# A change to a kernel

A Trainium2 kernel in Tile. Each change is traced through the code before it is run; then its result is given, and at the end why.

## The inputs

From the reference program:

~~~python
D_MODEL = 1024
BATCH = 1
SEQ = 1024
DEPTH = 1
CHUNK = 64
Q_BLOCK = 128
HEAD_DIM = 64
MIX_WIDTH = D_MODEL
A_WIDTH = MIX_WIDTH // 2
B_WIDTH = MIX_WIDTH - A_WIDTH
A_HEADS = A_WIDTH // HEAD_DIM
B_HEADS = B_WIDTH // HEAD_DIM
KV_LATENT = 128
IDX_HEADS = 4
IDX_DIM = 32
TOPK_MAX = 256
NUM_BUCKETS = 32
MAX_DISTANCE = 128
ROPE_BASE = 10000.0
RMS_EPS = 1e-6
GN_EPS = 1e-5
FFN_HIDDEN = ((-(-(8 * D_MODEL) // 3) + 255) // 256) * 256
IN_SIZES = [A_WIDTH, KV_LATENT, IDX_HEADS * IDX_DIM, IDX_DIM, IDX_HEADS,
            B_WIDTH, B_WIDTH, B_WIDTH, B_WIDTH]
IN_WIDTH = sum(IN_SIZES)
IN_OFFSETS = [int(o) for o in np.cumsum(IN_SIZES)[:-1]]
kernel_name = "hybrid_dsa_retention_chunk_causal"
_drawn_inputs = setup_inputs
def setup_inputs(seed: int = 0) -> dict:
    key = jax.random.key(seed)
    ks = jax.random.split(key, 20)
    f32 = jnp.float32
    def nrm(k, shape, fan_in):
        return jax.random.normal(k, shape, f32) * fan_in ** -0.5
    def gain(k, shape):
        return 1.0 + 0.02 * jax.random.normal(k, shape, f32)
    return {
        "x": jax.random.normal(ks[0], (BATCH, SEQ, D_MODEL), f32),
        "norm1_w": gain(ks[1], (DEPTH, D_MODEL)),
        "w_in": nrm(ks[2], (DEPTH, D_MODEL, IN_WIDTH), D_MODEL),
        "q_norm_w": gain(ks[3], (DEPTH, HEAD_DIM)),
        "k_norm_w": gain(ks[4], (DEPTH, HEAD_DIM)),
        "kv_norm_w": gain(ks[5], (DEPTH, KV_LATENT)),
        "w_uk": nrm(ks[6], (DEPTH, KV_LATENT, HEAD_DIM), KV_LATENT),
        "w_uv": nrm(ks[7], (DEPTH, KV_LATENT, HEAD_DIM), KV_LATENT),
        "rel_bias": 0.1 * jax.random.normal(ks[8], (NUM_BUCKETS, A_HEADS), f32),
        "ret_gn_w": gain(ks[9], (DEPTH, B_WIDTH)),
        "ret_gn_b": 0.02 * jax.random.normal(ks[10], (DEPTH, B_WIDTH), f32),
        "w_out": nrm(ks[11], (DEPTH, MIX_WIDTH, D_MODEL), MIX_WIDTH),
        "norm2_w": gain(ks[12], (DEPTH, D_MODEL)),
        "w_gate": nrm(ks[13], (DEPTH, D_MODEL, FFN_HIDDEN), D_MODEL),
        "w_up": nrm(ks[14], (DEPTH, D_MODEL, FFN_HIDDEN), D_MODEL),
        "w_down": nrm(ks[15], (DEPTH, FFN_HIDDEN, D_MODEL), FFN_HIDDEN),
    }
def setup_inputs(seed=0):
    import zlib
    import numpy as np
    out = dict(_drawn_inputs(seed))
    spreads = {}
    factors = {'q_norm_w': 8.0,
     'k_norm_w': 8.0,
     'kv_norm_w': 8.0,
     'rel_bias': 8.0,
     'ret_gn_w': 31.586,
     'ret_gn_b': 29.857,
     'norm2_w': 13.065}
    for name, (base, spread) in spreads.items():
        noise = np.random.default_rng([zlib.crc32(name.encode()), seed]).standard_normal(out[name].shape)
        drawn = base * np.exp(spread * noise) if base else spread * noise
        out[name] = __import__('jax').numpy.asarray(drawn.astype(out[name].dtype))
    for name, factor in factors.items():
        out[name] = (out[name] * factor).astype(out[name].dtype)
    return out
~~~

## The kernel

This version passes the check below. Parts that the changes do not touch are left out, as marked.

~~~python
import numpy as np
import concourse.bass as bass
import concourse.tile as tile
from concourse import mybir
F32 = mybir.dt.float32
F32R = mybir.dt.float32r
BF16 = mybir.dt.bfloat16
U32 = mybir.dt.uint32
AF = mybir.ActivationFunctionType
OP = mybir.AluOpType
AX = mybir.AxisListType
PSUM = bass.MemoryType.PSUM
S, D = 1024, 1024
NB = 8
KT = 8
H = 8
DH = 64
TOPK = 256
FFN = 2816
NH = FFN // 128
RMS_EPS = 1e-6
GN_EPS = 1e-5
C_Q, C_C, C_QB, C_KB, C_VB, C_GB = 0, 512, 804, 1316, 1828, 2340
NEG = -1.0e30
BIG = 3.0e38
SUB = 2
# ... lines 27 to 46 left out
    bits = np.tile((np.uint32(1) << np.arange(32, dtype=np.uint32))[None, :], (128, 1))
    eye = np.eye(128, dtype=f)
# ... lines 49 to 65 left out
def extent(v):
    lo = v.offset % v.ap[0][0] if v.ap[0][0] else 0
# ... lines 68 to 81 left out
class Thread:
    def __init__(self, limit, lanes, gate):
        self.limit, self.lanes, self.gate, self.queue, self.active = limit, lanes, gate, [], []
    def fill(self):
        while self.queue and len(self.active) < self.lanes:
            self.active.append(self.queue.pop(0))
        return self.active
class Layer:
    def __init__(self, tc, a, out, stack):
        self.tc, self.nc, self.a, self.out = tc, Engines(self, tc.nc), a, out
        self.clock = {"tensor": 0.0}
        self.busy = {"vector": [], "scalar": [], "gpsimd": []}
        self.issued_at, self.at, self.floor, self.issued = 0.0, 0.0, 0.0, 0
        self.written, self.touched, self.rings = {}, {}, {}
        self.x = a["x"][0]
        self.w_in, self.w_out = a["w_in"][0], a["w_out"][0]
# ... lines 98 to 103 stand in the diff
        ring.append(t[:].tensor.name)
        if len(ring) > bufs:
            self.written[ring[-1]] = [(0, 1 << 30, self.touched.get(ring[-1 - bufs], 0.0), "")]
        return t
    def pd(self, n=512):
        return self.new(self.ps, [128, 512], F32, "d", self.nd)[:, :n]
    def pt(self, n=512):
# ... lines 111 to 122 stand in the diff
        return self.new(self.per, [128, n], dt, tag, bufs)
    def first_loads(self):
        nc, a = self.nc, self.a
        self.half = self.sb([128, 16], tag="half")
        nc.vector.memset(self.half, -0.5)
        nc.scalar.activation(self.small(2, "ss2")[:, 0:1], self.half[:, 0:1], AF.Square)
        self.x_load(0, (nc.sync, nc.sync))
        self.n1 = self.sb([128, KT], tag="n1")
        nc.sync.dma_start(self.n1, a["n1"])
        warm = self.junk()
        nc.vector.memset(warm, 0.0)
        p = self.pd()
        for _ in range(WARM):
            nc.tensor.matmul(p, warm[:, :128], warm[:, :512], start=True, stop=True)
        self.x_load(1, (nc.scalar, nc.scalar))
# ... lines 138 to 147 left out
        self.eye = self.sb([128, 128], tag="eye")
# ... lines 149 to 163 left out
    def constants2(self):
        nc, a = self.nc, self.a
        self.cos = self.st([128, NB, 32], tag="cos")
        self.sin = self.st([128, NB, 32], tag="sin")
        nc.scalar.dma_start(self.cos, a["cos"])
        nc.scalar.dma_start(self.sin, a["sin"])
        self.causal = self.st([128, 128], tag="causal")
        nc.scalar.dma_start(self.causal, a["causal"])
        self.gnw = self.st([128, 512], tag="gnw")
        self.gnb = self.st([128, 512], tag="gnb")
        nc.scalar.dma_start(self.gnw, a["ret_gn_w"].to_broadcast([128, 512]))
        nc.scalar.dma_start(self.gnb, a["ret_gn_b"].to_broadcast([128, 512]))
# ... lines 176 to 190 stand in the diff
            nc.vector.tensor_tensor(bias[:, h:h + 4], bias[:, h:h + 4], far[:, h:h + 4, None].to_broadcast([128, 4, 256]),
                                    op=OP.subtract)
            if h == 4:
                nc.vector.memset(bias[0:64, :, 192:256], NEG)
                self.bias = bias
            yield
    def rsqrt(self, out, ssum, eps, more=None):
        nc = self.nc
        w = ssum.shape[1]
        t = self.small(16, "rq")[:, :w]
        if more is None:
            nc.vector.tensor_scalar(t, ssum, eps, None, op0=OP.add)
        else:
            nc.vector.tensor_scalar(t, ssum, more, eps, op0=OP.add, op1=OP.add)
        nc.gpsimd.tensor_tensor(out, t, self.half[:, :w], op=OP.pow)
    def wpair(self):
        return (self.sb([128, 2336], F32R, tag="whi", bufs=2), self.sb([128, 2336], F32R, tag="wlo", bufs=2))
    def chunk(self, parts, n):
        step = 4 if n <= 256 else 2
# ... lines 210 to 214 left out
    def pieces(self, loads, step, n, rows):
        nc = self.nc
        first, self.warm = not self.warm, True
        hi, lo = self.wpair()
        hi = hi[:, :rows * n].rearrange("p (k n) -> p k n", n=n)
        lo = lo[:, :rows * n].rearrange("p (k n) -> p k n", n=n)
        def fill():
            late = None
            for i, parts in enumerate(loads):
                if late:
# ... lines 225 to 231 stand in the diff
                    o += w
                ks = slice(i * step, i * step + step)
                sub = step // SUB if step % SUB == 0 else step
                for k0 in range(0, step, sub):
                    ks = slice(i * step + k0, i * step + k0 + sub)
                    if late:
                        late()
                    if first and i == 0:
                        nc.vector.tensor_copy(hi[:, ks, :], raw[:, k0:k0 + sub, :])
                    else:
                        nc.scalar.activation(hi[:, ks, :], raw[:, k0:k0 + sub, :], AF.Copy)
                    late = lambda ks=ks, raw=raw, k0=k0: nc.vector.tensor_tensor(
                        lo[:, ks, :], raw[:, k0:k0 + sub, :], hi[:, ks, :].bitcast(F32), op=OP.subtract)
# ... lines 245 to 250 stand in the diff
        hi = self.Thi[:, ks, slot, :]
        self.nc.scalar.activation(hi, v, AF.Copy)
        self.nc.vector.tensor_tensor(self.Tlo[:, ks, slot, :], v, hi.bitcast(F32), op=OP.subtract)
    def transpose_in(self, src, slot, g, scale=None):
        nc = self.nc
        p = self.pt()
# ... lines 257 to 262 left out
    def scale_in(self, p, slot, g, scale):
        nc = self.nc
        for k in range(4):
            kk = 4 * g + k
            nc.scalar.activation(self.Thi[:, kk, slot, :], p[:, k * 128:k * 128 + 128], AF.Identity,
                                 scale=scale[:, kk:kk + 1])
        for k in range(4):
            kk = 4 * g + k
            nc.vector.scalar_tensor_tensor(self.Tlo[:, kk, slot, :], p[:, k * 128:k * 128 + 128],
# ... lines 272 to 278 stand in the diff
            self.at = self.clock["tensor"] + 4.0
            self.go("root", self.x_weigh(b))
    def x_weigh(self, b):
        for g in range(2):
            x = self.xr[b][g].rearrange("p (k n) -> p k n", n=128)
            self.nc.vector.tensor_tensor(x, x, self.n1[:, 4 * g:4 * g + 4, None].to_broadcast([128, 4, 128]), op=OP.mult)
# ... lines 285 to 287 left out
    def x_block(self, b):
        nc = self.nc
        self.until(lambda: b < 4 or b in self.weighed, "root")
        for g in range(2):
            if b < 4:
                self.scale_in(self.xr[b][g], b, g, self.n1)
            else:
                self.split_in(self.xr[b][g], b % 4, g)
        if 4 <= b < NB - 2:
            self.x_load(b + 2, (nc.scalar, nc.scalar))
    def x_stats(self, b):
        nc = self.nc
        x = [self.ma[2 * (b % 2) + s] for s in range(2)]
        for s in range(2):
            nc.sync.dma_start(x[s], self.x[b * 128:(b + 1) * 128, 512 * s:512 * s + 512])
        yield
        ss = self.small(2, "ss2")
        for s in range(2):
            nc.scalar.activation(self.waste(512), x[s], AF.Square, scale=D ** -0.5, accum_out=ss[:, s:s + 1])
        self.rsqrt(self.rstd[:, b:b + 1], ss[:, 0:1], RMS_EPS, ss[:, 1:2])
        self.rooted.add(b)
        yield
        nc.vector.tensor_scalar(self.rsh[:, b:b + 1], self.rstd[:, b:b + 1], 0.5, None, op0=OP.mult)
        nc.vector.tensor_scalar(self.sqk[:, b, :], self.sqk[:, b, :], self.rstd[:, b:b + 1], None, op0=OP.mult)
        self.scaled.add(b)
        yield
    def stats(self, b):
        job = self.x_stats(b)
        self.at = self.clock["tensor"]
        next(job)
        self.go("root", job)
    def token_major(self, p, slot, w):
        nc = self.nc
        hi, lo = w
        for k in range(KT):
# ... lines 323 to 325 left out
            self.tick()
    def post_idx(self, b, p):
        nc = self.nc
        self.until(lambda: b in self.rooted and self.keyed >= b - 2, "root", "key")
        self.until(lambda: b < 6 or b - 4 in self.scored, "key", "sel")
        ci = self.st([128, 292], tag="ci", bufs=2)
# ... lines 332 to 338 stand in the diff
        nc = self.nc
        ss = self.small(2, "ssc")
        rc = self.small(2, "rc")
        nc.scalar.activation(self.waste(128), ci[:, :128], AF.Square, accum_out=ss[:, 0:1])
        self.rsqrt(rc[:, 0:1], ss[:, 0:1], 128 * RMS_EPS)
        pc = self.pt(128)
        nc.tensor.transpose(pc, ci[:, 0:128], self.eye)
        ct = self.st([128, 128], tag="ct", bufs=2)
        nc.scalar.activation(ct, pc, AF.Identity, scale=self.kvw)
# ... lines 348 to 351 left out
        nc.scalar.activation(kv, pk, AF.Identity, scale=rc[:, 0:1])
# ... lines 353 to 370 left out
        nc.scalar.activation(self.ikT[:, c], ptr[:, 128:256], AF.Copy)
        nc.vector.tensor_tensor(self.ikT[64:128, c], ptr[64:128, 128:256], self.ikT[64:128, c].bitcast(F32),
                                op=OP.subtract)
        self.keyed = b
        yield
    def post_q(self, b, c, p):
# ... lines 377 to 383 stand in the diff
        nc.scalar.activation(sq, q, AF.Square)
        ss = self.small(4, "ssq")
        nc.vector.tensor_reduce(ss, sq.rearrange("p (h d) -> p h d", d=DH), axis=AX.X, op=OP.add)
        self.rsqrt(self.rq[:, b, 4 * c:4 * c + 4], ss, DH * RMS_EPS)
        self.qready.add((b, c))
    def post_qk(self, b, pr, p):
# ... lines 390 to 392 left out
        for u in range(4):
            col = (0 if u < 2 else 8) + 2 * pr + (u % 2)
            nc.scalar.activation(z[:, u * 64:u * 64 + 64], p[:, u * 64:u * 64 + 64], AF.Identity,
                                 scale=self.sqk[:, b, col:col + 1])
        z4 = z.rearrange("p (u s d) -> p u s d", s=2, d=32)
        t = self.st([128, 256], tag="t1", bufs=2)
        t4 = t.rearrange("p (u s d) -> p u s d", s=2, d=32)
# ... lines 400 to 418 left out
        nc.scalar.activation(sg, p, AF.Tanh, scale=self.rsh[:, b:b + 1])
# ... lines 420 to 422 left out
        while (b, c) not in self.normed:
# ... lines 424 to 428 left out
    def retention(self, i, b, pr, r, v):
# ... lines 430 to 447 left out
        py = self.pt(256)
        st = self.state[:, pr, :]
# ... lines 450 to 462 left out
            self.mb[b] = self.mtile("mb", b)
# ... lines 464 to 485 left out
        nc.vector.tensor_tensor(yf, yf, self.gnw[:, c], op=OP.mult)
        nc.vector.tensor_tensor(yf, yf, self.gnb[:, c], op=OP.add)
        self.normed.add((b, pr // 2))
        yield
    def scores(self, b):
        nc = self.nc
# ... lines 492 to 498 stand in the diff
        self.scored.add(b)
# ... lines 500 to 520 stand in the diff
                    nc.vector.tensor_scalar(s, rl, self.iw[:, b, 0:1], 0.0, op0=OP.mult, op1=OP.add)
                else:
                    nc.vector.scalar_tensor_tensor(s, rl, self.iw[:, b, h:h + 1], s, op0=OP.mult, op1=OP.add)
                yield
        nc.vector.memset(sc[0:64, n - 64:n], -BIG)
    def topk(self, bs):
# ... lines 527 to 535 left out
        for i, b in enumerate(bs):
            junk = self.junk()
            n = (b + 1) * 128
            nc.vector.tensor_scalar(junk[:, :n], self.sc[b], 0.0, 0.0, op0=OP.is_ge, op1=OP.add,
                                    accum_out=cnt[:, i:i + 1])
# ... lines 541 to 546 left out
        for bit in range(30, -1, -1):
            for i, b in enumerate(bs):
                nc.scalar.activation(self.junk()[:, :(b + 1) * 128], self.sc[b], AF.Sign, bias=cd[:, i:i + 1].bitcast(F32),
                                     accum_out=cnt[:, i:i + 1])
# ... lines 551 to 563 left out
        for i, b in enumerate(bs):
            nc.vector.tensor_scalar(self.junk()[:, :(b + 1) * 128], self.sc[b], t[:, i:i + 1], 0.0, op0=OP.is_gt, op1=OP.add,
                                    accum_out=cnt[:, i:i + 1])
# ... lines 567 to 569 left out
        for i, b in enumerate(bs):
# ... lines 571 to 583 left out
            nc.vector.tensor_scalar(self.sc[b], c, -NEG, NEG, op0=OP.mult, op1=OP.add)
            yield
    def attention(self, b):
        nc = self.nc
        n = (b + 1) * 128
        near = min(n, 256)
# ... lines 590 to 596 stand in the diff
        nc.vector.tensor_tensor(qd.rearrange("p (h d) -> p h d", d=DH), self.q[b].rearrange("p (h d) -> p h d", d=DH),
                                self.rq[:, b, :, None].to_broadcast([128, H, DH]), op=OP.mult)
        yield
        p = self.pt()
        for hp in range(H // 2):
            nc.tensor.transpose(p[:, hp * 128:hp * 128 + 128], qd[:, hp * 128:hp * 128 + 128], self.eye)
        pv = p.rearrange("p (h n) -> p h n", n=128)
        dst = qT.rearrange("p (h s n) -> p h s n", s=2, n=128)
        half = [slice(64 * s, 64 * s + 64) for s in range(2)]
        for s in range(2):
            nc.scalar.activation(dst[half[s], :, s, :], pv[half[s]], AF.Identity, scale=self.qw[half[s]])
        for s in range(2):
            nc.vector.scalar_tensor_tensor(dst[half[1 - s], :, s, :], pv[half[s]], self.qw[half[s]],
                                           dst[half[s], :, s, :].bitcast(F32), op0=OP.mult, op1=OP.subtract)
        yield
        self.qused.add(b)
        nm = self.small(16, "nm", bufs=2)
        sums = self.small(8, "sums", bufs=2)
        last = None
# ... lines 616 to 622 stand in the diff
            for s in range(2):
                h = 2 * hp + s
                pl = self.new(self.ps, [128, self.lmax], F32, "l", 1)[:, :n]
                for c0 in range(0, n, 512):
                    w = min(512, n - c0)
                    for i, kk in enumerate((self.kkhi, self.kklo)):
# ... lines 629 to 645 left out
            todo = None
            for j0 in range(0, b + 1, 2):
                nj = min(2, b + 1 - j0)
                p = self.pt(nj * 256)
                for j in range(nj):
# ... lines 651 to 658 stand in the diff
                    self.pv(b, pa, *todo)
                todo = (j0, nj, ph, plo)
                self.busyL = j0 + nj <= b
                yield
            self.pv(b, pa, *todo)
# ... lines 664 to 670 stand in the diff
        p = self.pt()
        for hp in range(H // 2):
            nc.tensor.transpose(p[:, hp * 128:hp * 128 + 128], wide[:, hp * 128:hp * 128 + 128], self.eye)
        nc.vector.tensor_tensor(self.ma[b], self.ma[b], p, op=OP.mult)
        yield
        self.done.add(b)
# ... lines 677 to 683 stand in the diff
            c = slice(128 * hp, 128 * hp + 128)
            nc.vector.tensor_tensor(self.ma[b][low, c], pa[low, 0:128], t[low], op=OP.add)
            nc.vector.tensor_tensor(self.ma[b][high, c], pa[high, 128:256], t[high], op=OP.add)
        return add
    def pv(self, b, pa, j0, nj, ph, plo):
# ... lines 689 to 692 left out
    def select(self, bs):
        for b in bs:
            while b >= 4 and b - 2 not in self.done:
                yield
            yield from self.scores(b)
        yield from self.topk(bs)
        self.selected.update(bs)
    def charge(self, name, op, args, kw):
# ... lines 701 to 709 left out
        elif name in ("scalar", "sync"):
# ... lines 711 to 718 left out
        for v in aps:
            lo, hi = extent(v)
# ... lines 721 to 731 left out
        self.at = max(self.at, end)
# ... lines 733 to 754 left out
    def go(self, name, gen):
        self.threads[name].queue.append([gen, self.at])
    def step(self, th, job):
        n = self.issued
        back, self.at = self.at, job[1]
# ... lines 760 to 763 left out
    def tick(self):
        for th in self.threads.values():
            more = True
            while more:
                more = False
                for job in list(th.fill()):
                    now = self.clock["tensor"]
                    if job[1] + th.gate <= now and self.backlog() <= th.limit and self.step(th, job):
                        more = True
# ... lines 773 to 777 left out
    def drain(self, *names):
        idle = lambda: not any(self.threads[n].queue or self.threads[n].active for n in names)
        self.until(idle, *(names if names == ("w",) else self.threads))
    def evacuate(self):
        self.at = self.clock["tensor"]
    def plan(self):
        gu = lambda j: lambda: self.chunk([(self.w_gate, 128 * j, 128), (self.w_up, 128 * j, 128)], 256)
        col = lambda parts, n: lambda: self.chunk(parts, n)
        row = lambda r, g, c: lambda: self.chunk_rows(self.w_down, 128 * r, g, 512 * c)
        for half in range(2):
            for kind, parts, n in self.in_plan(half):
                yield col(parts, n)
        for half in range(2):
# ... lines 791 to 798 stand in the diff
        if self.wnext is None:
            self.wnext, fill = next(self.wplan)()
            self.go("w", fill)
        self.drain("w")
        w = self.wnext
        f = next(self.wplan, None)
        if f:
            self.wnext, fill = f()
            self.at = self.clock["tensor"]
            self.go("w", fill)
        return w
    def in_plan(self, half):
        kinds = {"q": C_Q, "v": C_VB, "g": C_GB}
        plan = [("idx", [(self.w_in, C_C, 292)], 292)]
        for kind, i in PLAN[half]:
            if kind == "qk":
                parts = [(self.w_in, C_QB + 128 * i, 128), (self.w_in, C_KB + 128 * i, 128)]
            else:
                parts = [(self.w_in, kinds[kind] + 256 * i, 256)]
            plan.append(((kind, i), parts, 256))
        return plan
    def in_proj(self, half, hook, start):
        bs = [4 * half + i for i in range(4)]
        plan = self.in_plan(half)
        for i, (kind, _, n) in enumerate(plan):
# ... lines 824 to 852 left out
                    self.post_g(b, kind[1], p)
            if i in start:
                start[i]()
    def out_prep(self, b):
# ... lines 857 to 868 stand in the diff
            for b in bs:
                p = self.pd(256)
                self.token_major(p, b % 4, w)
                xs = self.x1[b][c // 2][:, 256 * (c % 2):256 * (c % 2) + 256]
# ... lines 873 to 880 stand in the diff
        nc = self.nc
        x1 = self.x1[b]
        ss = self.small(2, "ss2")
        rs = self.small(1, "rs2", bufs=2)
        for s in range(2):
            nc.scalar.activation(self.waste(512), x1[s], AF.Square, accum_out=ss[:, s:s + 1])
        self.rsqrt(rs, ss[:, 0:1], D * RMS_EPS, ss[:, 1:2])
# ... lines 888 to 894 stand in the diff
            hh = self.st([128, 4, 512], F32R, tag="hh", bufs=1)
            hl = self.st([128, 4, 512], F32R, tag="hl", bufs=1)
            for j in range(g):
                hi, lo = self.weights()
                ps = [self.pd(), self.pd()]
# ... lines 900 to 911 left out
                th = self.st([128, 512], tag="th")
                nc.scalar.activation(th, ps[0], AF.Tanh, scale=0.5)
                nc.vector.scalar_tensor_tensor(th, th, 1.0, ps[0], op0=OP.add, op1=OP.mult)
                nc.vector.tensor_tensor(th, th, ps[1], op=OP.mult)
                nc.scalar.activation(hh[:, j, :], th, AF.Copy, scale=0.5)
# ... lines 917 to 941 stand in the diff
        self.Tlo = self.sb([128, KT, 4, 128], F32R, tag="Tlo")
        self.rstd = self.sb([128, NB], tag="rstd")
# ... lines 944 to 953 stand in the diff
        self.groups = [(0, 4), (4, 4), (8, 4), (12, 4), (16, 4), (20, 2)]
        self.made = self.kept = self.gates = self.gated = 0
        self.normed, self.qready, self.qused, self.scored = set(), set(), set(), set()
# ... lines 957 to 1004 stand in the diff
def build(tc, a, out):
    from contextlib import ExitStack
    with ExitStack() as stack:
        Layer(tc, a, out, stack).run()
# ... lines 1009 to 1024 left out
~~~

## The check

Each version is built for the chip and then run in the instruction-level simulator with its race detector on. The run must end, and the outputs must be finite and agree with the reference within bounds. A version can fail by a data race, a semaphore race, a deadlock, NaN or inf, wrong values, a read of memory that it has not written, or a refusal by the build. The simulator fills memory that was never written with NaN and refuses most reads of bytes that still belong to an earlier tile. Tile gives a tile its slot at its first write; tiles of one tag take their slots in the order in which the code first writes them, while other ready work may be reordered; a deadlock over slots is found when the kernel is built.

## Change 1, to the kernel above

~~~diff
--- before.py
+++ after.py
@@ -98,6 +98,7 @@
         self.w_gate, self.w_up, self.w_down = a["w_gate"][0], a["w_up"][0], a["w_down"][0]
         pool = lambda n, **k: stack.enter_context(tc.tile_pool(name=n, **k))
         self.per = pool("per", bufs=1)
+        self.early = None
     def new(self, pool, shape, dt, tag, bufs):
         t = pool.tile(shape, dt, tag=tag, name=tag, bufs=bufs)
         ring = self.rings.setdefault(tag, [])
@@ -111,12 +112,14 @@
         return self.new(self.ps, [128, 512], F32, "t", self.nt)[:, :n]
     def sb(self, shape, dt=F32, tag=None, bufs=1):
         return self.new(self.per, shape, dt, tag, bufs)
+    def at_(self, shape, dt=F32, tag=None, bufs=1):
+        return self.new(self.early, shape, dt, tag, bufs)
     def st(self, shape, dt=F32, tag=None, bufs=1):
         return self.new(self.stage, shape, dt, tag, bufs)
     def L(self, n):
         return self.st([128, self.lmax], tag="L", bufs=2)[:, :n]
     def junk(self):
-        return self.sb([128, 1024], BF16, tag="junk")
+        return self.at_([128, 1024], BF16, tag="junk")
     def waste(self, n):
         return self.sb([128, 512], BF16, tag="waste")[:, :n]
     def small(self, n, tag, dt=F32, bufs=4):
@@ -176,15 +179,15 @@
         self.n2 = self.sb([128, KT], tag="n2")
         nc.scalar.dma_start(self.n2, a["norm2_w"].rearrange("o (k p) -> p (o k)", p=128))
         nc.vector.tensor_scalar(self.n2, self.n2, D ** 0.5, None, op0=OP.mult)
-        self.bits = self.sb([128, 32], U32, tag="bits")
+        self.bits = self.at_([128, 32], U32, tag="bits")
         nc.scalar.dma_start(self.bits, a["bits"])
         self.big = self.sb([128, 1], tag="big")
         nc.vector.memset(self.big, BIG)
     def bias_tables(self):
         nc, a = self.nc, self.a
-        far = self.sb([128, 8], tag="far")
+        far = self.at_([128, 8], tag="far")
         nc.scalar.dma_start(far, a["rel_bias"][15:16, :].to_broadcast([128, 8]))
-        bias = self.sb([128, H, 256], tag="bias")
+        bias = self.at_([128, H, 256], tag="bias")
         nc.scalar.dma_start(bias, a["near"])
         yield
         for h in (0, 4):
@@ -225,7 +228,7 @@
                     late()
                     late = None
                 tag, bufs = ("sc", 2) if first and i == 3 else ("wraw", 3)
-                raw = self.sb([128, 1024], tag=tag, bufs=bufs)[:, :step * n].rearrange("p (k n) -> p k n", n=n)
+                raw = (self.at_ if tag == "sc" else self.sb)([128, 1024], tag=tag, bufs=bufs)[:, :step * n].rearrange("p (k n) -> p k n", n=n)
                 o = 0
                 for src, w in parts:
                     nc.sync.dma_start(raw[:, :, o:o + w], src.rearrange("(k p) n -> p k n", p=128))
@@ -245,6 +248,54 @@
                     yield
             late()
         return (hi, lo), fill()
+    def quad(self, pr, n):
+        got = self.quads.setdefault(pr, [])
+        while len(got) < n and pr < NH // 2:
+            r, c = divmod(len(got), 2)
+            q = self.st([128, 2, 4, 128], tag="quad", bufs=6)
+            for u, w in enumerate((self.w_gate, self.w_up)):
+                self.nc.sync.dma_start(q[:, u], w[512 * c:512 * c + 512, 256 * pr + 128 * r:256 * pr + 128 * r + 128]
+                                       .rearrange("(k p) n -> p k n", p=128))
+            got.append(q)
+        return got
+    def factor(self, pr, m):
+        nc = self.nc
+        q = self.quad(pr, 4)
+        if m == 0:
+            self.quad(pr + 1, 2)
+        new = lambda: self.st([128, 2, 4, 128], tag="S", bufs=2)
+        add = lambda out, a, b, op: nc.vector.tensor_tensor(out, a, b, op=op)
+        if m == 2:
+            self.s1, self.s2 = new(), new()
+            add(self.s1, q[2], q[3], OP.add)
+            add(self.s2, self.s1, q[0], OP.subtract)
+            return self.s2
+        if m == 3:
+            return self.s1
+        if m == 4:
+            s3 = new()
+            add(s3, q[0], q[2], OP.subtract)
+            return s3
+        if m == 5:
+            add(self.s2, q[1], self.s2, OP.subtract)
+            return self.s2
+        return q[{0: 0, 1: 1, 6: 3}[m]]
+    def chunk_parts(self, items):
+        nc = self.nc
+        hi, lo = [t[:, :1024 * len(items)].rearrange("p (i u k n) -> p i u k n", u=2, k=4, n=128) for t in self.wpair()]
+        def fill():
+            late = None
+            for i, (pr, m) in enumerate(items):
+                if late:
+                    late()
+                src = self.factor(pr, m)
+                nc.scalar.activation(hi[:, i], src, AF.Copy)
+                late = lambda i=i, src=src: nc.vector.tensor_tensor(lo[:, i], src, hi[:, i].bitcast(F32), op=OP.subtract)
+                if m in (5, 6):
+                    self.quad(pr + 1, m - 2)
+                yield
+            late()
+        return (hi, lo), fill()
     def split_in(self, src, slot, g):
         v = src.rearrange("p (k n) -> p k n", n=128)
         ks = slice(4 * g, 4 * g + 4)
@@ -272,7 +323,7 @@
                                            scale[:, kk:kk + 1], self.Thi[:, kk, slot, :].bitcast(F32),
                                            op0=OP.mult, op1=OP.subtract)
     def x_load(self, b, queues):
-        xr = self.xr[b] = [self.sb([128, 512], tag="mb_", bufs=8) for _ in range(2)]
+        xr = self.xr[b] = [self.at_([128, 512], tag="mb_", bufs=8) for _ in range(2)]
         for s in range(2):
             queues[s].dma_start(xr[s], self.a["xt"][b, :, 512 * s:512 * s + 512])
         if b >= 4:
@@ -332,7 +383,7 @@
         nc.scalar.activation(ci, p, AF.Identity, scale=self.rstd[:, b:b + 1])
         nc.vector.tensor_scalar(self.iw[:, b, :], ci[:, 288:292], 0.5, None, op0=OP.mult)
         if b >= 2:
-            self.iq[b] = self.sb([128, 128], tag="iq", bufs=4)
+            self.iq[b] = self.at_([128, 128], tag="iq", bufs=4)
             nc.vector.tensor_copy(self.iq[b], ci[:, 128:256])
         self.go("key", self.keys(b, ci))
     def keys(self, b, ci):
@@ -377,7 +428,7 @@
         nc = self.nc
         if c == 0:
             self.until(lambda: b < 4 or b - 4 in self.qused, *self.threads)
-            self.q[b] = self.sb([128, 512], tag="q", bufs=4)
+            self.q[b] = self.at_([128, 512], tag="q", bufs=4)
         q = self.q[b][:, c * 256:(c + 1) * 256]
         nc.scalar.activation(q, p, AF.Identity, scale=self.rstd[:, b:b + 1])
         sq = self.st([128, 256], tag="t1", bufs=2)
@@ -492,7 +543,7 @@
         n = (b + 1) * 128
         while self.keyed < b:
             yield
-        dup = self.sb([128, 512], tag="rl", bufs=2)
+        dup = self.at_([128, 512], tag="rl", bufs=2)
         nc.vector.tensor_copy(dup.rearrange("p (h r d) -> p h r d", r=4, d=32),
                               self.iq[b].rearrange("p (h d) -> p h d", d=32)[:, :, None, :].to_broadcast([128, 4, 4, 32]))
         yield
@@ -500,21 +551,21 @@
         pq = self.pt()
         for h in range(4):
             nc.tensor.transpose(pq[:, h * 128:h * 128 + 128], dup[:, h * 128:h * 128 + 128], self.eye)
-        iqT = self.sb([128, 512], F32R, tag="iqT", bufs=1)
+        iqT = self.at_([128, 512], F32R, tag="iqT", bufs=1)
         nc.scalar.activation(iqT, pq, AF.Copy)
         for r0 in (32, 96):
             r = slice(r0, r0 + 32)
             nc.vector.tensor_tensor(iqT[r], pq[r], iqT[r].bitcast(F32), op=OP.subtract)
         yield
         yield
-        sc = self.sb([128, 1024], tag="sc", bufs=2)[:, :n]
+        sc = self.at_([128, 1024], tag="sc", bufs=2)[:, :n]
         self.sc[b] = sc
         for c0 in range(0, n, 512):
             w = min(512, n - c0)
             for h in range(4):
                 p = self.pt(w)
                 nc.tensor.matmul(p, iqT[:, h * 128:h * 128 + 128], self.ikT[:, c0:c0 + w], start=True, stop=True)
-                rl = self.sb([128, 512], tag="rl", bufs=2)[:, :w]
+                rl = self.at_([128, 512], tag="rl", bufs=2)[:, :w]
                 nc.scalar.activation(rl, p, AF.Relu, scale=32 ** -0.5)
                 s = sc[:, c0:c0 + w]
                 if h == 0:
@@ -590,7 +641,7 @@
         far = n - near
         while self.bias is None or b >= 2 and b not in self.selected:
             yield
-        qT = self.sb([128, 1024], F32R, tag="qT", bufs=1)
+        qT = self.at_([128, 1024], F32R, tag="qT", bufs=1)
         while not {(b, 0), (b, 1)} <= self.qready:
             yield
         qd = self.L(512)
@@ -616,7 +667,7 @@
         for hp in range(H // 2):
             bias = self.bias[:, 2 * hp:2 * hp + 2, 256 - near:]
             if b >= 2:
-                mb = self.sb([128, 2, 256], tag="mb")
+                mb = self.at_([128, 2, 256], tag="mb")
                 nc.vector.tensor_tensor(mb, bias, self.sc[b][:, None, far:n].to_broadcast([128, 2, near]), op=OP.add)
                 bias = mb
             Ls = []
@@ -651,8 +702,8 @@
                     for s in range(2):
                         nc.tensor.transpose(p[:, (2 * j + s) * 128:(2 * j + s + 1) * 128],
                                             Ls[s][:, (j0 + j) * 128:(j0 + j + 1) * 128], self.eye)
-                ph = self.sb([128, 512], F32R, tag="ph", bufs=2)[:, :nj * 256]
-                plo = self.sb([128, 512], F32R, tag="plo", bufs=2)[:, :nj * 256]
+                ph = self.at_([128, 512], F32R, tag="ph", bufs=2)[:, :nj * 256]
+                plo = self.at_([128, 512], F32R, tag="plo", bufs=2)[:, :nj * 256]
                 nc.scalar.activation(ph, p, AF.Copy)
                 nc.vector.tensor_tensor(plo, p, ph.bitcast(F32), op=OP.subtract)
                 if todo:
@@ -664,7 +715,7 @@
             last = self.heads_out(b, hp, pa)
         rec = self.small(8, "rec", bufs=2)
         nc.vector.reciprocal(rec, sums)
-        wide = self.sb([128, 512], tag="rl", bufs=2)
+        wide = self.at_([128, 512], tag="rl", bufs=2)
         nc.scalar.activation(wide.rearrange("p (h d) -> p h d", d=DH), rec[:, :, None].to_broadcast([128, H, DH]), AF.Copy)
         yield
         last()
@@ -677,7 +728,7 @@
     def heads_out(self, b, hp, pa):
         nc = self.nc
         low, high = slice(0, 64), slice(64, 128)
-        t = self.sb([128, 128], tag="oT")
+        t = self.at_([128, 128], tag="oT")
         nc.scalar.activation(t[low], pa[high, 0:128], AF.Copy)
         nc.scalar.activation(t[high], pa[low, 128:256], AF.Copy)
         def add():
@@ -791,8 +842,13 @@
             for c in range(4):
                 yield col([(self.w_out, 256 * c, 256)], 256)
             for j0, g in self.groups:
-                for j in range(g):
-                    yield gu(j0 + j)
+                if half == 0:
+                    for j in range(g):
+                        yield gu(j0 + j)
+                else:
+                    parts = [(j0 // 2 + i, m) for i in range(g // 2) for m in range(7)]
+                    for i in range(0, len(parts), 2):
+                        yield lambda i=i, parts=parts: self.chunk_parts(parts[i:i + 2])
                 for c in range(2):
                     yield row(j0, g, c)
     def weights(self):
@@ -857,12 +913,12 @@
         nc = self.nc
         self.split_in(self.ma[b], b % 4, 0)
         self.transpose_in(self.mb[b], b % 4, 1)
-        self.x1[b] = [self.mtile("ma", b), self.mtile("mb", b)]
+    def x1_load(self, b, tiles):
+        self.x1[b] = tiles
         for s in range(2):
-            nc.sync.dma_start(self.x1[b][s], self.x[b * 128:(b + 1) * 128, 512 * s:512 * s + 512])
-    def out_proj(self, half):
-        nc = self.nc
-        bs = [4 * half + i for i in range(4)]
+            self.nc.sync.dma_start(self.x1[b][s], self.x[b * 128:(b + 1) * 128, 512 * s:512 * s + 512])
+    def out_proj(self, bs, norm):
+        nc = self.nc
         late = []
         for c in range(4):
             w = self.weights()
@@ -873,8 +929,8 @@
                 self.evacuate()
                 nc.vector.tensor_tensor(xs, p, xs, op=OP.add)
                 if c == 3:
-                    late.append(self.norm2(b))
-                    if b % 4 in (1, 2, 3):
+                    late.append(norm(b))
+                    if len(late) > 1:
                         late.pop(0)()
         return late
     def norm2(self, b):
@@ -888,7 +944,108 @@
         xn = self.sb([128, 1024], tag="wraw", bufs=3)
         for s in range(2):
             nc.vector.tensor_scalar(xn[:, 512 * s:512 * s + 512], x1[s], rs, None, op0=OP.mult)
+        if b >= 4:
+            return lambda: self.turned(b, xn)
         return lambda: [self.transpose_in(xn[:, 512 * g:512 * g + 512], b % 4, g, self.n2) for g in range(2)]
+    def split_part(self, m, t, src):
+        c = slice(128 * t, 128 * t + 128)
+        self.nc.scalar.activation(self.Phi[:, m, :, c], src, AF.Copy)
+        self.nc.vector.tensor_tensor(self.Plo[:, m, :, c], src, self.Phi[:, m, :, c].bitcast(F32), op=OP.subtract)
+    def turned(self, b, xn):
+        nc = self.nc
+        x = self.st([128, 8, 128], tag="cc", bufs=2)
+        for g in range(2):
+            p = self.pt()
+            for k in range(4):
+                nc.tensor.transpose(p[:, k * 128:k * 128 + 128], xn[:, 512 * g + k * 128:512 * g + k * 128 + 128], self.eye)
+            nc.vector.tensor_tensor(x[:, 4 * g:4 * g + 4, :], p.rearrange("p (k n) -> p k n", n=128),
+                                    self.n2[:, 4 * g:4 * g + 4, None].to_broadcast([128, 4, 128]), op=OP.mult)
+        if b < 6:
+            self.xa = x
+            for g in range(2):
+                self.split_part(g, b - 4, x[:, 4 * g:4 * g + 4, :])
+            return
+        (a1, a2), (b1, b2) = [(y[:, 0:4, :], y[:, 4:8, :]) for y in (self.xa, x)]
+        t1, t2, t3, t4 = [self.st([128, 4, 128], tag=n) for n in ("u2", "u3", "p5", "th")]
+        sub = lambda out, p, q: nc.vector.tensor_tensor(out, p, q, op=OP.subtract)
+        sub(t1, b1, a1)
+        sub(t2, b2, t1)
+        self.split_part(2, b - 6, t2)
+        self.split_part(3, b - 6, t1)
+        sub(t3, b2, b1)
+        self.split_part(4, b - 6, t3)
+        sub(t4, a2, t2)
+        self.split_part(5, b - 6, b2)
+        self.split_part(6, b - 6, t4)
+    def silu(self, gate, up, hh, hl):
+        nc = self.nc
+        th = self.st([128, 512], tag="th")
+        nc.scalar.activation(th, gate, AF.Tanh, scale=0.5)
+        nc.vector.scalar_tensor_tensor(th, th, 1.0, gate, op0=OP.add, op1=OP.mult)
+        nc.vector.tensor_tensor(th, th, up, op=OP.mult)
+        nc.scalar.activation(hh, th, AF.Copy, scale=0.5)
+        nc.vector.scalar_tensor_tensor(hl, th, 0.5, hh.bitcast(F32), op0=OP.mult, op1=OP.subtract)
+    def gate_up(self, part, late, hh, hl):
+        nc = self.nc
+        flat = lambda c: c.rearrange("p i n -> p (i n)")
+        two = lambda p: p.rearrange("p (u n) -> p u n", n=256)
+        keep = lambda name: self.st([128, 2, 256], tag=name)
+        for m in range(7):
+            hi, lo = part()
+            if m in (0, 1, 3):
+                bank = two(self.pd())
+                if m == 0:
+                    X = bank
+                if m == 3:
+                    Z = bank
+            else:
+                bank = Z if m == 5 else X
+            for u in range(2):
+                for k in range(4):
+                    first = m in (0, 1, 3) and u == 0 and k == 0
+                    for i, (w, t) in enumerate(((hi, self.Phi), (hi, self.Plo), (lo, self.Phi))):
+                        nc.tensor.matmul(bank[:, u, :], w[:, u, k, :], t[:, m, k, :], start=first and i == 0,
+                                         stop=(k == 3 and i == 2), skip_group_check=True)
+                    self.tick()
+                if m == 1 and u == 0 and late:
+                    late.pop(0)()
+            self.evacuate()
+            if m == 0:
+                p1 = keep("p1")
+                nc.scalar.activation(p1, X, AF.Copy)
+            elif m == 1:
+                c1 = self.st([128, 2, 2, 256], tag="cc", bufs=2)
+                nc.vector.tensor_tensor(c1[:, :, 0, :], bank, p1, op=OP.add)
+            elif m == 2:
+                u2 = keep("u2")
+                nc.scalar.activation(u2, X, AF.Copy)
+            elif m == 3:
+                p5 = keep("p5")
+                nc.scalar.activation(p5, Z, AF.Copy)
+            elif m == 4:
+                u3 = keep("u3")
+                nc.scalar.activation(u3, X, AF.Copy)
+                c2 = self.st([128, 2, 2, 256], tag="cc", bufs=2)
+                nc.vector.tensor_tensor(c2[:, :, 1, :], u3, p5, op=OP.add)
+            elif m == 5:
+                nc.vector.tensor_tensor(c1[:, :, 1, :], Z, u2, op=OP.add)
+                self.silu(flat(c1[:, 0]), flat(c1[:, 1]), hh[:, 0, :], hl[:, 0, :])
+            else:
+                nc.scalar.activation(c2[:, :, 0, :], X, AF.Copy)
+                self.silu(flat(c2[:, 0]), flat(c2[:, 1]), hh[:, 1, :], hl[:, 1, :])
+    def ffn_fast(self, late):
+        both = [self.sb([128, 4096], F32R, tag=t).rearrange("p (i j n) -> p i j n", i=2, n=512) for t in ("Thi", "Tlo")]
+        for i, (j0, g) in enumerate(self.groups):
+            hh, hl = [t[:, i % 2] for t in both]
+            ready = []
+            def part():
+                if not ready:
+                    hi, lo = self.weights()
+                    ready.extend((hi[:, i], lo[:, i]) for i in range(hi.shape[1]))
+                return ready.pop(0)
+            for pr in range(g // 2):
+                self.gate_up(part, late, hh[:, 2 * pr:2 * pr + 2, :], hl[:, 2 * pr:2 * pr + 2, :])
+            self.down(1, j0, g, hh, hl)
     def ffn(self, half, late, last):
         nc = self.nc
         for j0, g in self.groups:
@@ -917,25 +1074,28 @@
                 nc.vector.scalar_tensor_tensor(hl[:, j, :], th, 0.5, hh[:, j, :].bitcast(F32), op0=OP.mult, op1=OP.subtract)
             if j0 == self.groups[-1][0]:
                 last()
-            for c in range(2):
-                hi, lo = self.weights()
-                for t0 in (0, 2):
-                    ps = [self.pd(), self.pd()]
-                    for js in (range(g - 1), range(g - 1, g)):
-                        for i in range(2):
-                            ts = slice(128 * (t0 + i), 128 * (t0 + i) + 128)
-                            for j in js:
-                                nc.tensor.matmul(ps[i], hh[:, j, ts], hi[:, j, :], start=(j == 0), stop=False)
-                                nc.tensor.matmul(ps[i], hh[:, j, ts], lo[:, j, :], start=False, stop=False)
-                                nc.tensor.matmul(ps[i], hl[:, j, ts], hi[:, j, :], start=False, stop=(j == g - 1))
-                                self.tick()
-                    self.evacuate()
+            self.down(half, j0, g, hh, hl)
+    def down(self, half, j0, g, hh, hl):
+        nc = self.nc
+        for c in range(2):
+            hi, lo = self.weights()
+            for t0 in (0, 2):
+                ps = [self.pd(), self.pd()]
+                for js in (range(g - 1), range(g - 1, g)):
                     for i in range(2):
-                        b = 4 * half + t0 + i
-                        xs = self.x1[b][c]
-                        nc.vector.tensor_tensor(xs, ps[i], xs, op=OP.add)
-                        if j0 == self.groups[-1][0]:
-                            nc.scalar.dma_start(self.out[0, b * 128:(b + 1) * 128, 512 * c:512 * c + 512], xs)
+                        ts = slice(128 * (t0 + i), 128 * (t0 + i) + 128)
+                        for j in js:
+                            nc.tensor.matmul(ps[i], hh[:, j, ts], hi[:, j, :], start=(j == 0), stop=False)
+                            nc.tensor.matmul(ps[i], hh[:, j, ts], lo[:, j, :], start=False, stop=False)
+                            nc.tensor.matmul(ps[i], hl[:, j, ts], hi[:, j, :], start=False, stop=(j == g - 1))
+                            self.tick()
+                self.evacuate()
+                for i in range(2):
+                    b = 4 * half + t0 + i
+                    xs = self.x1[b][c]
+                    nc.vector.tensor_tensor(xs, ps[i], xs, op=OP.add)
+                    if j0 == self.groups[-1][0]:
+                        nc.scalar.dma_start(self.out[0, b * 128:(b + 1) * 128, 512 * c:512 * c + 512], xs)
     def run(self):
         nc = self.nc
         self.Thi = self.sb([128, KT, 4, 128], F32R, tag="Thi")
@@ -944,10 +1104,6 @@
         self.rsh = self.sb([128, NB], tag="rsh")
         self.iw = self.sb([128, NB, 4], tag="iw")
         self.rq = self.sb([128, NB, 8], tag="rq8")
-        self.V = self.sb([128, NB, 128], F32R, tag="V")
-        self.kkhi = self.sb([128, 1024], F32R, tag="kkhi")
-        self.kklo = self.sb([128, 1024], F32R, tag="kklo")
-        self.ikT = self.sb([128, 1024], F32R, tag="ikT")
         self.q, self.sc, self.ma, self.mb, self.v, self.mv_, self.iq, self.x1 = {}, {}, {}, {}, {}, {}, {}, {}
         self.xr, self.bias = {}, None
         self.threads = {n: Thread(*v) for n, v in THREADS.items()}
@@ -957,48 +1113,67 @@
         self.busyL = self.warm = False
         self.rooted, self.scaled, self.weighed = set(), set(), set()
         self.selected, self.done, self.keyed = set(), set(), -1
-        self.wplan, self.wnext = self.plan(), None
+        self.wplan, self.wnext, self.quads = self.plan(), None, {}
         self.body()
     def body(self):
         nc = self.nc
-        with self.tc.tile_pool(name="s12", bufs=1, reuse_waits="tile") as self.stage, \
-                self.tc.tile_pool(name="p12", bufs=1, space=PSUM, reuse_waits="tile") as self.ps:
-            self.nd, self.nt = 3, 4
-            self.state = self.st([128, 4, 128], tag="state")
-            nc.vector.memset(self.state, 0.0)
-            self.lmax = 512
-            self.first_loads()
+        from contextlib import ExitStack
+        sbuf = lambda n: self.tc.tile_pool(name=n, bufs=1, reuse_waits="tile")
+        psum = lambda n: self.tc.tile_pool(name=n, bufs=1, space=PSUM, reuse_waits="tile")
+        with sbuf("early") as self.early:
+            with sbuf("s12") as self.stage, psum("p12") as self.ps:
+                self.first_stages()
+            with sbuf("s34") as self.stage, psum("p34") as self.ps:
+                self.nd, self.nt = 3, 3
+                self.lmax = 1024
+                for b in range(4, NB):
+                    self.ma[b] = self.mtile("ma", b)
+                    self.go("att", self.attention(b))
+                late = self.out_proj(range(4), self.norm2)
+                self.ffn(0, late, lambda: (self.drain("sel", "att"), [self.out_prep(b) for b in range(4, NB)]))
+        with sbuf("s5") as self.stage, psum("p5") as self.ps:
+            self.nd, self.nt = 6, 2
+            for b in range(4, NB):
+                self.x1_load(b, [self.st([128, 512], tag="x1", bufs=8) for _ in range(2)])
+            self.Phi = self.st([128, 7, 4, 256], F32R, tag="Phi")
+            self.Plo = self.st([128, 7, 4, 256], F32R, tag="Plo")
+            late = self.out_proj((4, 6, 5, 7), self.norm2)
+            self.ffn_fast(late)
+    def first_stages(self):
+        nc = self.nc
+        self.kkhi = self.at_([128, 1024], F32R, tag="kkhi")
+        self.kklo = self.at_([128, 1024], F32R, tag="kklo")
+        self.ikT = self.at_([128, 1024], F32R, tag="ikT")
+        self.V = self.at_([128, NB, 128], F32R, tag="V")
+        self.nd, self.nt = 3, 4
+        self.state = self.st([128, 4, 128], tag="state")
+        nc.vector.memset(self.state, 0.0)
+        self.lmax = 512
+        self.first_loads()
+        for b in range(4):
+            self.ma[b] = self.mtile("ma", b)
+        def tables():
+            self.constants2()
+            for b in range(4, NB):
+                self.go("root", self.x_stats(b))
+            self.go("bias", self.bias_tables())
+            self.go("sel", self.select([2, 3]))
+            for b in range(4, NB):
+                self.go("sel", self.select([b]))
+        def begin():
             for b in range(4):
-                self.ma[b] = self.mtile("ma", b)
-            def tables():
-                self.constants2()
-                for b in range(4, NB):
-                    self.go("root", self.x_stats(b))
-                self.go("bias", self.bias_tables())
-                self.go("sel", self.select([2, 3]))
-                for b in range(4, NB):
-                    self.go("sel", self.select([b]))
-            def begin():
-                for b in range(4):
-                    self.go("att", self.attention(b))
-            self.in_proj(0, lambda b: self.x_block(b + 4), {0: tables, 1: begin})
-            self.in_proj(1, lambda b: (self.drain("ret", "att"), self.out_prep(b - 4)), {})
-        with self.tc.tile_pool(name="s34", bufs=1, reuse_waits="tile") as self.stage, \
-                self.tc.tile_pool(name="p34", bufs=1, space=PSUM, reuse_waits="tile") as self.ps:
-            self.nd, self.nt = 3, 3
-            self.lmax = 1024
-            for b in range(4, NB):
-                self.ma[b] = self.mtile("ma", b)
                 self.go("att", self.attention(b))
-            late = self.out_proj(0)
-            self.ffn(0, late, lambda: (self.drain("sel", "att"), [self.out_prep(b) for b in range(4, NB)]))
-            late = self.out_proj(1)
-            self.ffn(1, late, lambda: None)
+        def prep(b):
+            self.drain("ret", "att")
+            self.out_prep(b)
+            self.x1_load(b, [self.mtile("ma", b), self.mtile("mb", b)])
+        self.in_proj(0, lambda b: self.x_block(b + 4), {0: tables, 1: begin})
+        self.in_proj(1, lambda b: prep(b - 4), {})
     def mtile(self, kind, b):
         if kind == "mb":
-            return self.sb([128, 512], tag="mb_", bufs=8)
+            return self.at_([128, 512], tag="mb_", bufs=8)
         if b < 4:
-            return self.sb([128, 512], tag="maA", bufs=4)
+            return self.at_([128, 512], tag="maA", bufs=4)
         return self.st([128, 512], tag="maB", bufs=4)
 _INS = ["x", "norm1_w", "w_in", "q_norm_w", "k_norm_w", "kv_norm_w", "w_uk", "w_uv", "rel_bias",
         "ret_gn_w", "ret_gn_b", "w_out", "norm2_w", "w_gate", "w_up", "w_down"]
~~~

### Trace

1. Hunks in order.
- `early` pool and `at_`; `junk`, `bits`, `far`, `bias`, `sc`, `mb_`, `iq`, `q`, `rl`, `iqT`, `qT`, `mb`, `ph`, `plo`, `oT`, `maA` move from `per` to `early`, as do `V`, `kkhi`, `kklo`, `ikT`.
- `quad`, `factor`, `chunk_parts`: new weight feed, tags `quad` (6), `S` (2), into `whi`/`wlo`.
- `plan`: half 1 yields pairs of (pr, m) instead of `gu`.
- `out_prep` split, `x1_load` added; `out_proj(bs, norm)`.
- `norm2`, `split_part`, `turned`: `Phi`/`Plo`, tags `cc`, `u2`, `u3`, `p5`, `th`.
- `silu`, `gate_up`, `ffn_fast`: seven products per pair of hidden tiles, PSUM tag `d`; new `Thi`/`Tlo` tiles.
- `down` extracted; `body` gains pools `s5`/`p5` (6 + 2 banks).

2. Algebra. `divmod(len(got), 2)` gives q0=A11, q1=A12, q2=A21, q3=A22, with r the hidden half and c the K half. With a1, a2 from blocks 4,5 and b1, b2 from 6,7: s1=q2+q3, s2=s1-q0, s3=q0-q2, s4=q1-s2; t1=b1-a1, t2=b2-t1, t3=b2-b1, t4=a2-t2. The products are P1=q0a1, P2=q1a2, P6=s2t2, P5=s1t1, P7=s3t3, P3=s4b2 and q3t4.
`c1[..0]`=P2+P1, which is q0a1+q1a2. Bank X goes P1, P1+P6 (`u2`), +P7 (`u3`), +q3t4. `c1[..1]`=Z+u2=P5+P3+P1+P6, the C12 of Winograd. `c2[..1]`=u3+p5, C22. `c2[..0]`=X after m=6, C21, its sign carried by t4=a2-t2. The identities hold.

3. Index match. Phi's k slice holds feature 512g+128k+p; `quad` reads rows `512 * c` as `"(k p) n -> p k n"`, the same. Columns `256 * pr + 128 * r` are hidden tile 2pr+r, stored at `hh[:, 2 * pr + r]` within the group, since `parts` starts at `j0 // 2`. Token columns run 4,5 then 6,7, and `down` uses `b = 4 * half + t0 + i`. These agree.

4. Are the pairs (4,6) and (5,7) formed correctly? In `out_proj((4, 6, 5, 7))` at c=3: 4 appended; 6 appended, turned(4) sets `xa`; 5 appended, turned(6) uses xa of 4; 7 appended, turned(5) sets `xa`; turned(7) remains. Columns: `b - 4` for 4,5 gives 0,1; `b - 6` for 6,7 gives 0,1. m=0 and m=1 read only Phi[0] and Phi[1], complete after turned(5). The last job is popped at `if m == 1 and u == 0 and late`, before m=2 reads Phi[2]. No column is read before its write. For half 0, `len(late) > 1` pops at b=1,2,3, as before.

5. PSUM. `start=first and i == 0` clears bits over the full 2 KiB bank on all four quadrants at u=0, k=0; u=1 then finds clear bits and overwrites, as the Trainium skill's PSUM page says for the first matmul in a bank. At m=2, 4, 6 on X and m=5 on Z no start is given, so the set bits accumulate. Could ACT's copy of X collide with m=2? Both name the same tile, so Tile orders them; the PSUM page allows a synchronised read in mid-group. Could u=1 pass ahead of u=0's start? The same bank, engine and weight tile are used, and TensorE writes land in issue order by that page. Each `gate_up` takes three `d` tiles (X, P2, Z) out of six; `p5` is 6+2=8 banks. `l` is only for attention, drained earlier. Whether `matmul` takes `skip_group_check` rests on the builder; nothing printed denies it.

6. `quad` ring of 6. pr=0 fills slots 0-3 and `self.quad(pr + 1, 2)` fills 4,5. The third of pr=1 comes at m=5 and needs a slot of pr=0: q0 is last read at m=4 by `add(s3, q[0], q[2], ...)`. The fourth, at m=6, needs one more slot: q2 is also last read at m=4, and q1 at m=5. At m=0 of pr=1, two of pr=2 come, and by then all four slots of pr=0 are needed, q3's too. q3's last reader is the deferred `lo` subtraction of m=6. Is it written first? The chunk is [(0,6),(1,0)]: trip 1 runs `late()` before `factor`. When 6 ends a chunk the final `late()` precedes. Middle trip pr=1: chunk [(1,5),(1,6)] has `late()` before m=6 and q1 has no remaining reader. Last: pr=10 has chunks of 2,2,2,1, and `pr < NH // 2` stops quad(11). No slot cycle.

7. `S` ring of 2: s3 takes s1's slot; s1's last reader is m=3's `lo`, issued before m=4 either by the chunk end or by `late()`. s2 is rewritten in place at m=5 after m=2's `late`. The next s1 and s2 find both slots' readers already written. This closes.

8. Chunk hand-over. `part` calls `weights()` only with `ready` empty, so both items' matmuls are issued before the fill that reuses that `whi` slot. Counts: g=4 gives 14 parts, 7 chunks, two `gate_up` of 7; g=2 gives 7. A chunk uses 2048 of 2336 columns. Then two rows for `down`. The plan order agrees.

9. `cc` ring of 2: x4, x6, x5, x7, then c1, c2. x5 takes x4's slot after turned(6), its last reader. x7 is written in m=1, before c1's first write at the end of m=1. c2 follows x7's last use. `u2`, `u3`, `p5`, `th` are shared with `turned`, 512 elements each; turned(7) finishes in issue order before `u2` at m=2.

10. `Thi` retaken as [128, 4096]: the same 16 KiB; old readers are half 1's `token_major`, all issued before `ffn_fast`; `turned` writes Phi, not Thi. The `i % 2` halves are [128,4,512].

11. Pool lifetimes. After `early` closes, are its tiles read? `norm2`, `turned` and `down` use `n2`, `eye`, `waste`, `xn` in `per`, and `x1` loaded in `s5`. `junk` and `bits` belong to selection, drained by `last`. The w_out chunk prefetched across the boundary uses `wraw` and `wpair` in `per`. Half 0's output DMAs still read `maA`/`mb_`; `reuse_waits="tile"` covers their reuse.

12. Operands. Each new add has at most one PSUM input, on VectorE; the scalar copies write F32R to SBUF. All start at partition 0, so no quadrant mismatch. `quad` DMAs have 128 partitions and contiguous last dims.

13. Space in `s5`, bytes: x1 16384, Phi 28672, Plo 28672, quad 24576, S 8192, cc 8192, th 2048, p1/u2/u3/p5 8192: 124928. `per`: Thi+Tlo 32768, whi+wlo 37376, wraw 12288, waste 1024, eye 512: 83968. Together 208896 against about 212800, leaving about 3900. Printed small ones: rstd, rsh, iw, rq8 448; half, n1, n2, big about 160; small() rings padded to 32 bytes about 1100 to 1700. Allocations in the left-out lines (139 to 163 among them) decide the rest, so the total cannot be formed. No printed line exceeds the limit. In the earlier stages the sum of `per` and `early` is the old `per`.

14. Weighing. No race, cycle or unwritten read follows from the printed lines. The riskiest new access is Phi[2] to Phi[6] for block 7, closed by `late.pop(0)()` at m=1. A residual risk is a space refusal in `s5`, with `skip_group_check` behind it; neither is shown. The expected outcome is a pass.

Verdict before the run: it passes the check (chance of passing: 75 in 100).

### Result

The version passed the check. It also gave the right result on a Trainium2 chip.

## Why change 1 passed

A near version deadlocked:

~~~text
DeadlockException: Deadlock detected!
Tile p1_11789 (needed by I-11793, InstTensorTensor from kernel.py::76) is waiting for a slot of tag 'p1' (without tag= or offset=, a tile's tag is its name) of pool 's5' (bufs=1); all of that tag's slots are held by p1_11761.
Tile cc_11819 (needed by I-11820, InstTensorTensor from kernel.py::76) is waiting for a slot of tag 'cc' (without tag= or offset=, a tile's tag is its name) of pool 's5' (bufs=2); all of that tag's slots are held by cc_11710, cc_11776.
[cut]
~~~

From that version to this one (the hunks that bear on the fault; 3 others are left out):

~~~diff
--- before.py
+++ after.py
@@ -977,5 +967,5 @@
             return
         (a1, a2), (b1, b2) = [(y[:, 0:4, :], y[:, 4:8, :]) for y in (self.xa, x)]
-        t1, t2, t3, t4 = [self.st([128, 4, 128], tag=n) for n in ("p1", "u2", "u3", "p5")]
+        t1, t2, t3, t4 = [self.st([128, 4, 128], tag=n) for n in ("u2", "u3", "p5", "th")]
         sub = lambda out, p, q: nc.vector.tensor_tensor(out, p, q, op=OP.subtract)
         sub(t1, b1, a1)
~~~

The place that could most easily have broken is the last `turned` job, for block 7. It is popped inside `gate_up` at `if m == 1 and u == 0 and late`, when the copy of P1 from m=0 already sits in `p1` and its reader, the add into `c1`, is still to be written at the end of m=1.

In the near version `turned` named its temporaries `("p1", "u2", "u3", "p5")`. `p1` has one slot, so t1 (`p1_11789`) waits for the P1 copy (`p1_11761`) to be released. The only reader of that copy is the `c1` add, which needs a `cc` slot. Both `cc` slots are held by `cc_11710` and `cc_11776`, the x of blocks 5 and 7, which this same `turned` still has to read. The printed part of the message, which is cut after them, lists these two waits.

This version uses `("u2", "u3", "p5", "th")`. `gate_up` first writes those at m=2, m=4, m=3 and, inside `silu`, m=5, all after the job. So t1 to t4 get slots, x of 5 and 7 are released, and `c1` and `c2` follow.

The rule comes from the message: a single-slot tag cannot be rewritten while its holder's pending reader waits on the writer.

The trace in hindsight. The forecast was right. Step 9 decided it: it placed the `cc` takes of x5, x7, `c1` and `c2` in order and closed the shared tags with `turned(7)` finishing "in issue order before `u2` at m=2". It did not say that `p1` is live across that job, the one tag that must stay out of `turned`. Step 12 is false where it says that the scalar copies write F32R: those of `gate_up` into `p1`, `u2`, `u3`, `p5` and `c2` write F32, since `st` defaults to it, and only the copies into `Phi`, `hi` and `hh` write F32R. The verdict does not turn on this. The space total in step 13 and the acceptance of `skip_group_check` in step 5 rested on left-out lines or on the builder; the result settles both, as no refusal came. Step 14 named the Phi columns of block 7 as riskiest, while the near version failed over slots.

To carry over. When a deferred job is run in the middle of a routine and borrows that routine's single-slot tags, list which tags hold a value whose reader comes after the job, and check that the reader does not itself need a slot the job holds.
